# A change to a kernel

A Trainium2 kernel in Tile. Each change is traced through the code before it is run; then its result is given, and at the end why.

## The inputs

From the reference program:

~~~python
D_MODEL = 1024
BATCH = 1
SEQ = 256
DEPTH = 1
HEAD_DIM = 64
SWA_Q_HEADS = 8
SWA_KV_HEADS = 2
SWA_GROUP = SWA_Q_HEADS // SWA_KV_HEADS
WINDOW = 128
FOX_HEADS = 8
Q_BLOCK = 128
N_EXPERTS = 32
TOP_K = 4
D_FF = D_MODEL
SWIGLU_LIMIT = 7.0
SWIGLU_ALPHA = 1.702
EXPERT_BLOCK = 256
LN_EPS = 1e-5
DEEPNORM_ALPHA = (2.0 * DEPTH) ** 0.25
DEEPNORM_BETA = (8.0 * DEPTH) ** -0.25
SWA_Q_W = SWA_Q_HEADS * HEAD_DIM
SWA_KV_W = SWA_KV_HEADS * HEAD_DIM
FOX_W = FOX_HEADS * HEAD_DIM
IN_SPLITS = (SWA_Q_W, SWA_KV_W, SWA_KV_W, FOX_W, FOX_W, FOX_W, FOX_HEADS, D_MODEL, D_MODEL)
IN_WIDTH = sum(IN_SPLITS)
kernel_name = 'hybrid_swa_sink_fox_moe_deepnorm'
_drawn_inputs = setup_inputs
def setup_inputs(seed: int = 0) -> dict:
    key = jax.random.key(seed)
    ks = jax.random.split(key, 20)
    beta = DEEPNORM_BETA
    def dense(k, shape, fan_in, scale=1.0):
        return jax.random.normal(k, shape, jnp.float32) * (scale * fan_in ** -0.5)
    kin = jax.random.split(ks[0], len(IN_SPLITS))
    in_scales = (1.0, 1.0, beta, 1.0, 1.0, beta, 1.0, 1.0, 1.0)
    w_in = jnp.concatenate([dense(kin[i], (DEPTH, D_MODEL, w), D_MODEL, in_scales[i]) for i, w in enumerate(IN_SPLITS)], axis=-1)
    return {
        'x': jax.random.normal(ks[1], (BATCH, SEQ, D_MODEL), jnp.float32),
        'w_in': w_in,
        'b_forget': 2.0 + 4.0 * jax.random.uniform(ks[2], (DEPTH, FOX_HEADS), jnp.float32),
        'sink': 0.5 * jax.random.normal(ks[3], (DEPTH, SWA_KV_HEADS, SWA_GROUP), jnp.float32),
        'w_proj_swa': dense(ks[4], (DEPTH, SWA_Q_W, D_MODEL), SWA_Q_W, beta),
        'w_proj_fox': dense(ks[5], (DEPTH, FOX_W, D_MODEL), FOX_W, beta),
        'w_out': dense(ks[6], (DEPTH, D_MODEL, D_MODEL), D_MODEL, beta),
        'ln1_g': 1.0 + 0.02 * jax.random.normal(ks[7], (DEPTH, D_MODEL), jnp.float32),
        'ln1_b': 0.02 * jax.random.normal(ks[8], (DEPTH, D_MODEL), jnp.float32),
        'w_router': dense(ks[9], (DEPTH, D_MODEL, N_EXPERTS), D_MODEL),
        'b_router': 0.01 * jax.random.normal(ks[10], (DEPTH, N_EXPERTS), jnp.float32),
        'w_gate_up': dense(ks[11], (DEPTH, N_EXPERTS, D_MODEL, 2 * D_FF), D_MODEL, beta),
        'b_gate_up': 0.01 * jax.random.normal(ks[12], (DEPTH, N_EXPERTS, 2 * D_FF), jnp.float32),
        'w_down': dense(ks[13], (DEPTH, N_EXPERTS, D_FF, D_MODEL), D_FF, beta),
        'b_down': 0.01 * jax.random.normal(ks[14], (DEPTH, N_EXPERTS, D_MODEL), jnp.float32),
        'ln2_g': 1.0 + 0.02 * jax.random.normal(ks[15], (DEPTH, D_MODEL), jnp.float32),
        'ln2_b': 0.02 * jax.random.normal(ks[16], (DEPTH, D_MODEL), jnp.float32),
    }
def setup_inputs(seed=0):
    import zlib
    import numpy as np
    out = dict(_drawn_inputs(seed))
    spreads = {}
    factors = {'b_forget': 41.224,
     'sink': 24.195,
     'b_router': 6.54,
     'b_gate_up': 26.253,
     'b_down': 8.0,
     'ln2_g': 8.11,
     'ln2_b': 8.14}
    for name, (base, spread) in spreads.items():
        noise = np.random.default_rng([zlib.crc32(name.encode()), seed]).standard_normal(out[name].shape)
        drawn = base * np.exp(spread * noise) if base else spread * noise
        out[name] = __import__('jax').numpy.asarray(drawn.astype(out[name].dtype))
    for name, factor in factors.items():
        out[name] = (out[name] * factor).astype(out[name].dtype)
    return out
~~~

## The kernel

This version passes the check below. Parts that the changes do not touch are left out, as marked.

~~~python
import math
from contextlib import ExitStack
import numpy as np
import concourse.bass as bass
import concourse.tile as tile
from concourse import mybir
from concourse.bass import ds
F32 = mybir.dt.float32
F32R = mybir.dt.float32r
I32 = mybir.dt.int32
AF = mybir.ActivationFunctionType
OP = mybir.AluOpType
AX = mybir.AxisListType
ET = mybir.EngineType
PSUM = bass.MemoryType.PSUM
P = 128
D = 1024
T = 256
NE = 32
CAP = 64
NEXTRA = T // CAP - 1
NSLOT = 16
OVER = 12
REST = 10
SMALL = 20
EPS = 1e-5
ALPHA = 2.0 ** 0.25
BIG = 1.0e30
QA, KA, VA, QF, KF, VF, FL, GA, GF, WIN = 0, 512, 640, 768, 1280, 1792, 2304, 2312, 3336, 4360
def layer(tc, x, w_in, b_forget, sink, w_proj_swa, w_proj_fox, w_out, ln1_g, ln1_b, w_router, b_router,
          w_gate_up, b_gate_up, w_down, b_down, ln2_g, ln2_b, out):
    nc = tc.nc
    x, w_in, out = x[0], w_in[0], out[0]
    w_gate_up, w_down = w_gate_up[0], w_down[0]
    pe, act, dve, pool, sp = nc.tensor, nc.scalar, nc.vector, nc.gpsimd, nc.sync
    def row_bcast(ap, n):
        return bass.AP(tensor=ap.tensor, offset=ap.offset, ap=[[0, P], [1, n]])
    with ExitStack() as ctx:
        per = ctx.enter_context(tc.tile_pool(name="per", bufs=1))
        slot_of = [4, 5, 1, 0, 7, 8, 2, 3, 9, 6]
        small = ExitStack()
        slots = {i: small.enter_context(tc.tile_pool(name=f"slot{i}", bufs=1, side="right")) for i in reversed(slot_of)}
        ctx.enter_context(tc.manual_schedule())
        def slot_tile(i, dt=F32):
            return slots[i].tile([P, 4096], dt, name="w", tag="w")
        h_perm = per.tile([P, 2, 8, P], F32, name="h_perm")
        ident = per.tile([P, P], F32, name="ident")
        bT = per.tile([P, 8, 2, NE], F32, name="bT")
        iota_s = per.tile([P, CAP], F32, name="iota_s")
        posm = per.tile([P, 2, NE], F32, name="posm")
        gate = per.tile([P, 2, NE], F32, name="gate")
        novf = per.tile([1, 1], I32, name="novf")
        oexp = per.tile([1, NSLOT], I32, name="oexp")
        ooff = per.tile([P, NSLOT], F32, name="ooff")
        cnt = per.tile([P, NE], F32, name="cnt")
        ones = per.tile([P, P], F32, name="ones")
        eps = per.tile([P, 1], F32, name="eps")
        gcol = per.tile([P, 2, 8], F32, name="gcol")
        warm = per.tile([P, 1], F32, name="warm")
        tri = per.tile([P, P], F32, name="tri")
        alpha_i = per.tile([P, P], F32, name="alpha_i")
        top = per.tile([P, 2, 8], F32, name="top")
        mask = per.tile([P, 2, NE], F32, name="mask")
        sel = per.tile([P, 2, 4, NE], F32, name="sel")
        def carve(tl, state, shape):
            n = int(np.prod(shape))
            v = tl[:, state[0]:state[0] + n]
            state[0] += n
            assert state[0] <= 4096
            names = "abcd"[:len(shape)]
            if len(shape) > 1:
                v = v.rearrange("p (" + " ".join(names) + ") -> p " + " ".join(names),
                                **{k: s for k, s in zip(names, shape)})
            return v
        flip = [0]
        def evac(dst, src, scale=None):
            flip[0] ^= 1
            if flip[0]:
                act.activation(dst, src, AF.Copy, scale=1.0 if scale is None else scale)
            elif scale is None:
                dve.tensor_copy(dst, src)
            else:
                dve.tensor_scalar(dst, src, scale, None, op0=OP.mult)
        def table(func):
            act.activation(warm, eps, func)
        def split(hi, lo, src):
            act.activation(hi, src, AF.Copy)
            dve.tensor_tensor(lo, src, hi.bitcast(F32), op=OP.subtract)
        items = [("G", 0, q) for q in range(4)]
# ... lines 90 to 93 left out
        def fetch(kind, e, q, r, n=1):
            src, m = (w_gate_up, 2) if kind == "G" else (w_down, 4)
            src = src[e].rearrange("a (p c) n -> p (a c) n", c=8)[:, m * q:m * q + m * n, :]
            sp.dma_start(r.rearrange("p (c n) -> p c n", c=m * n), src)
        def fetch_last(k, r):
            src = w_down[NE - 1].rearrange("(p c) n -> p c n", c=8)[:, :, 512 * k:512 * k + 512]
            dst = r.rearrange("p (c n) -> p c n", c=8)
            cuts = (0, 2, 4, 6, 7, 8) if k else (0, 4, 6, 7, 8)
            for c0, c1 in zip(cuts, cuts[1:]):
                sp.dma_start(dst[:, c0:c1], src[:, c0:c1])
        def big_tile():
            return big[nxt[0] // 2 % 5].tile([P, 2 * 4096], F32, name="ww", tag="ww")
        def load_next(n=1):
            while n > 0 and nxt[0] < len(items):
                i = nxt[0]
                kind, e, q = items[i]
                if i < SMALL:
                    where[kind, e, q] = slot_tile(slot_of[i % 10])
                    fetch(kind, slice(e, e + 1), q, where[kind, e, q])
                    m = 1
                else:
                    if not big:
                        small.close()
                        for u in reversed(range(5)):
                            big.append(ctx.enter_context(tc.tile_pool(name=f"two{u}", bufs=1, side="right")))
                        big.reverse()
                    r = big_tile()
                    for a in range(2):
                        where[kind, e, q + a] = r[:, 4096 * a:4096 * a + 4096]
                    if i + 2 < len(items):
                        fetch(kind, slice(e, e + 1), q, r, 2)
                    else:
                        for k in range(2):
                            fetch_last(k, where[kind, e, k])
                    m = 2
                nxt[0] += m
                n -= m
# ... lines 131 to 145 left out
        with tc.tile_pool(name="hd", bufs=1) as hd:
            x_sb = hd.tile([P, 2, D], F32, name="x_sb")
            for t in range(2):
                sp.dma_start(x_sb[:, t], x[t * P:(t + 1) * P])
            wr = hd.tile([P, 8, NE], F32, name="wr")
            brt = hd.tile([P, NE], F32, name="brt")
            lnr = hd.tile([16, P], F32, name="lnr")
            SUBS = [[(KA, 128)], [(VA, 128), (FL, 8)], [(QA, 128), (QA + 256, 128)], [(QA + 128, 128), (QA + 384, 128)]]
# ... lines 154 to 156 left out
            def load_in(i):
                r = waits[i % 3 if i < 12 else i % 2]
                n = sum(m for _, m in SUBS[i])
                raws[i] = []
                o = 0
                for n0, m in SUBS[i]:
                    dst = r[:, 8 * o:8 * (o + m)].rearrange("p (c n) -> p c n", n=m)
                    sp.dma_start(dst, w_in_v[:, :, n0:n0 + m])
                    raws[i].append(dst)
                    o += m
            p2_ctx = ExitStack()
            with ExitStack() as at_ctx:
                at_pool = ExitStack()
                at = at_pool.enter_context(tc.tile_pool(name="at", bufs=1))
                pjp = at_ctx.enter_context(tc.tile_pool(name="pj", bufs=2, space=PSUM))
                scp = at_ctx.enter_context(tc.tile_pool(name="sc", bufs=3, space=PSUM))
                tpp = at_ctx.enter_context(tc.tile_pool(name="tp", bufs=3, space=PSUM))
                for i in range(3):
                    load_in(i)
                jp = kf[:, 0, :P].bitcast(I32)
                pool.iota(jp, pattern=[[1, P]], base=0, channel_multiplier=-1)
                dve.tensor_scalar(ident, jp, 0.0, None, op0=OP.is_equal)
                dve.tensor_scalar(alpha_i, ident, ALPHA, None, op0=OP.mult)
                pool.iota(iota_s, pattern=[[1, CAP]], base=1, channel_multiplier=0,
                          allow_small_or_imprecise_dtypes=True)
                dve.memset(eps, EPS)
                pool.memset(ones, 1.0)
                bfb = at.tile([P, 8], F32, name="bfb")
                sp.dma_start(bfb, row_bcast(b_forget, 8))
                snk = at.tile([P, 8], F32, name="snk")
                sp.dma_start(snk, row_bcast(sink, 8))
                dve.tensor_scalar(tri, jp, 0.0, None, op0=OP.is_ge)
                neg1 = at.tile([P, P], F32R, name="neg1")
                act.activation(neg1, ones, AF.Copy, scale=-1.0)
                odd = at.tile([P, 2], F32, name="odd")
                bgu = s8[:2 * NE, 0:1024]
                for k in range(2):
                    sp.dma_start(bgu[NE * k:NE * k + NE], b_gate_up[0][:, 1024 * k:1024 * k + 1024])
                v = at.tile([P, 2, 640], F32, name="v")
                cau = at.tile([P, 2, P], F32, name="cau")
                swa = at.tile([P, 3, P], F32, name="swa")
                dve.tensor_scalar(cau[:, 1], jp, 0.0, -BIG, op0=OP.is_gt, op1=OP.mult)
                dve.tensor_scalar(swa[:, 1], jp, 0.0, BIG, op0=OP.is_le, op1=OP.mult)
                tmp = cau[:, 0]
                dve.tensor_scalar(tmp, jp, -1.0, None, op0=OP.mult)
                for b in (0, 2):
                    dve.tensor_sub(swa[:, b], tmp, cau[:, 1])
                dve.scalar_tensor_tensor(swa[:, 1], tmp, float(P), swa[:, 1], op0=OP.add, op1=OP.add)
                dve.memset(cau[:, 0], 0.0)
                dve.tensor_reduce(odd[:, 0:1], ident[:, 1::2], axis=AX.X, op=OP.add)
                dve.tensor_reduce(odd[:, 1:2], ident[:, 0::2], axis=AX.X, op=OP.add)
                LF = at.tile([P, 2, 2, P], F32, name="S", bufs=2)
                pool.memset(LF, 0.0)
                x_v = x_sb.rearrange("p t (i c) -> p t c i", c=8)
                def turn_x(t, c0):
                    pt = (tpp if t else pjp).tile([P, 4, P], F32, name="tp" if t else "pj")
                    for c in range(4):
                        pe.transpose(pt[:, c, :], x_v[:, t, c0 + c, :], ident)
                    cs = slice(c0, c0 + 4)
                    split(xh[:, cs, t * P:(t + 1) * P], xl[:, cs, t * P:(t + 1) * P], pt)
                hls = {}
                def split_in(i, parts=(0, 1)):
                    if i >= len(SUBS):
                        return
                    n = sum(m for _, m in SUBS[i])
                    if i not in hls:
                        tl = slot_tile(1 + i % 3, F32R)
                        hls[i] = [tl[:, 8 * n * k:8 * n * (k + 1)].rearrange("p (c n) -> p c n", n=n) for k in (0, 1)]
                    for q in parts:
                        cs = slice(4 * q, 4 * q + 4)
                        for k, r in enumerate(raws[i]):
# ... lines 228 to 231 left out
                            else:
                                split(*[a[:, cs, 128 * k:128 * k + m] for a in hls[i]], r[:, cs])
                    if 1 in parts and i != 11:
                        nx = i + 3 if i < 11 else i + 2
                        if nx < len(SUBS):
                            load_in(nx)
                def projT(i, dst, scale=None):
                    hi, lo = hls[i]
                    n = hi.shape[2] // P
                    pt = pjp.tile([P, 2, T], F32, name="pj")
                    for j in range(n):
                        cs = slice(j * P, (j + 1) * P)
                        for c in range(8):
                            pe.matmul(pt[:, j, :], hi[:, c, cs], xh[:, c, :], start=c == 0, stop=False)
                            pe.matmul(pt[:, j, :], hi[:, c, cs], xl[:, c, :], start=False, stop=False)
                            pe.matmul(pt[:, j, :], lo[:, c, cs], xh[:, c, :], start=False, stop=c == 7)
                    evac(dst, pt if n > 1 else pt[:, 0], scale)
                def projN(i, dst):
                    hi, lo = hls[i]
                    n = hi.shape[2]
                    pt = pjp.tile([P, 2, 256], F32, name="pj")
                    for t in range(2):
                        ts = slice(t * P, (t + 1) * P)
                        for c in range(8):
                            pe.matmul(pt[:, t, :n], xh[:, c, ts], hi[:, c, :], start=c == 0 and t == 0, stop=False)
                            pe.matmul(pt[:, t, :n], xh[:, c, ts], lo[:, c, :], start=False, stop=False)
                            pe.matmul(pt[:, t, :n], xl[:, c, ts], hi[:, c, :], start=False, stop=c == 7 and t == 1)
                    for d, c0, c1 in dst:
                        evac(d, pt[:, :, c0:c1])
                fl = at.tile([P, 2, 8], F32, name="fl")
# ... lines 262 to 272 left out
                lf = at.tile([P, 2, 8], F32, name="lf")
                z, az, e1, u1, ln_u, d1, m1 = [at.tile([P, 2, 8], F32, name=f"lf{i}") for i in range(7)]
# ... lines 275 to 290 left out
                cum = at.tile([P, 2, 384], F32R, name="cum")
                cq = at.tile([P, 2, 8], F32, name="cq")
                def cums():
                    pt = tpp.tile([P, 2, T], F32, name="tp")
# ... lines 295 to 298 left out
                    hi = at.tile([P, 2, T], F32R, name="S", bufs=2)
                    act.activation(hi, pt, AF.Copy)
                    even = hi.bitcast(F32)
                    lo = at.tile([P, 2, T], F32, name="PT")
# ... lines 303 to 307 left out
                    pq = tpp.tile([P, 2, 8], F32, name="tp")
# ... lines 309 to 316 left out
                nsnk = at.tile([P, 8], F32, name="nsnk")
                dve.tensor_scalar(nsnk, snk, -1.0, None, op0=OP.mult)
                st, PTs = {}, {}
                PTb.append(at.tile([P, 2, 384], F32, name="PT"))
                def scores(i):
# ... lines 322 to 324 left out
                    sc = [scp.tile([P, 384], F32, name="sc") for _ in range(2)]
# ... lines 326 to 335 left out
                    S = at.tile([P, 2, 384], F32, name="S", bufs=2)
                    mx = at.tile([P, 2, 2], F32, name="mx", bufs=2)
                    sm = at.tile([P, 2, 2], F32, name="sm", bufs=2)
# ... lines 339 to 358 left out
                    if not fox:
                        es = at.tile([P, 2, 2], F32, name="es", bufs=2)
# ... lines 361 to 369 left out
                def transposes(i):
                    S, PT = st[i], PTb[i % 2]
                    for s in range(2):
                        pt = tpp.tile([P, 384], F32, name="tp")
                        for b in range(3):
                            pe.transpose(pt[:, b * P:(b + 1) * P], S[:, s, b * P:(b + 1) * P], ident)
                        act.activation(PT[:, s], pt, AF.Copy)
                    PTs[i] = PT
                def pv(i):
                    fox, j = divmod(i, 4)
                    PT = PTs[i]
                    yt = tpp.tile([P, T], F32, name="tp")
                    for b, (o0, o1, c0) in enumerate(((0, 256, 0), (128, 256, 256))):
                        for s in range(2):
                            vc = 128 + 64 * (2 * j + s) if fox else 64 * s
                            pe.matmul(yt[64 * s:64 * s + 64, o0:o1], v[:, b, vc:vc + 64],
                                      PT[:, s, c0:c0 + o1 - o0], start=b == 0, stop=b == 1)
                    split(yh[:, fox, j], yl[:, fox, j], yt)
                hl, more2 = {}, []
                def split_u(u):
                    if u >= 32:
                        return
                    w, k = divmod(u, 2)
                    src = wpa[:, w] if w < 4 else wpf[:, w - 4] if w < 8 else wo[(w - 8) // 4][:, w % 4]
                    if 4 < u < 9:
                        w_r = more[:, 1024 * (u - 5):1024 * (u - 4)].rearrange("p (k n) -> p k n", k=2)
                    elif u > 23 and u % 2 == 0:
                        if u == 24:
                            more2.append(slot_tile(9, F32R))
                        w_r = more2[0][:, 512 * (u - 24):512 * (u - 22)].rearrange("p (k n) -> p k n", k=2)
                    else:
                        w_r = p2.tile([P, 2, 512], F32R, name="w_r", bufs=5)
# ... lines 402 to 405 left out
                for i in range(10):
# ... lines 407 to 418 left out
                    if i == 0:
                        pt = tpp.tile([P, 8, 2 * NE], F32, name="tp")
                        for c in range(8):
                            pe.transpose(pt[:, c, :], bgu.rearrange("e (p c) -> e c p", c=8)[:, c, :],
                                         ident[:2 * NE, :2 * NE])
                        act.activation(bT.rearrange("p c k e -> p c (k e)"), pt, AF.Copy)
                        cums()
                        sp.dma_start(wr, w_router[0].rearrange("(c p) e -> p c e", c=8))
                        for k, g in enumerate((ln1_g, ln1_b)):
                            sp.dma_start(lnr[8 * k:8 * k + 8], g[0].rearrange("(c p) -> c p", c=8))
                            sp.dma_start(gcol[:, k], g[0].rearrange("(p c) -> p c", c=8))
                        sp.dma_start(brt, row_bcast(b_router, NE))
                        load_next(2)
                    if i == 7:
                        wpa, wpf = [slot_tile(n).rearrange("p (u n) -> p u n", n=D) for n in (1, 0)]
                        wps = w_proj_swa[0].rearrange("(k j p) n -> k p j n", k=2, p=64)
                        for k in range(2):
                            sp.dma_start(wpa[64 * k:64 * k + 64], wps[k])
                        sp.dma_start(wpf, w_proj_fox[0].rearrange("(j p) n -> p j n", p=P))
                    if i > 7:
                        if i == 8:
                            wo = [slot_tile(2 + k).rearrange("p (u n) -> p u n", n=D) for k in range(2)]
                        sp.dma_start(wo[i - 8], w_out[0].rearrange("(k c p) n -> k p c n", p=P, k=2)[i - 8])
                    if i == 8:
                        at_pool.close()
                        p2 = p2_ctx.enter_context(tc.tile_pool(name="p2", bufs=1))
# ... lines 445 to 452 left out
            xp = ctx.enter_context(tc.tile_pool(name="xp", bufs=2, space=PSUM))
            gp = ctx.enter_context(tc.tile_pool(name="gp", bufs=2, space=PSUM))
            accp = ctx.enter_context(tc.tile_pool(name="acc", bufs=1, space=PSUM))
            def acc_tiles():
                return [[accp.tile([P, 512], F32, name=f"acc{t}{k}") for k in range(2)] for t in range(2)]
            wb = hd.tile([P, 8, NE], F32, name="wb")
            gnat = hd.tile([P, 2, 8], F32, name="gnat")
            sums = hd.tile([P, 2, NE], F32, name="sums")
            lower = acc_tiles()
            banks = {(0, n0): lower[n0 // 2][n0 % 2] for n0 in range(4)}
            for i in range(2):
                banks[1, i] = gp.tile([P, 512], F32, name="G")
                banks[1, 2 + i] = xp.tile([P, 512], F32, name="X")
            def mix_lo(n0):
                ns = slice(2 * n0, 2 * n0 + 2)
                dve.tensor_tensor(xl[:, ns], raw_f[:, ns], xh[:, ns].bitcast(F32), op=OP.subtract)
            for n, u in enumerate((*range(13), 14, 13, 15)):
                br, j, half = u // 8, u % 8 // 2, u % 2
                hi, lo = hl[u]
                for n0 in (2 * half, 2 * half + 1):
                    pt = banks[br, n0].rearrange("p (i t) -> p i t", t=T)
                    for i in range(2):
                        cs = slice((2 * (n0 % 2) + i) * P, (2 * (n0 % 2) + i + 1) * P)
                        pe.matmul(pt[:, i, :], hi[:, cs], yh[:, br, j, :], start=j == 0 and i == 0, stop=False)
                        pe.matmul(pt[:, i, :], hi[:, cs], yl[:, br, j, :], start=False, stop=False)
                        pe.matmul(pt[:, i, :], lo[:, cs], yh[:, br, j, :], start=False, stop=j == 3 and i == 1)
                    if j == 3:
                        ns = slice(2 * n0, 2 * n0 + 2)
                        if br == 0:
                            dve.tensor_mul(raw_a[:, ns], raw_a[:, ns], pt)
                        else:
                            dve.tensor_mul(raw_f[:, ns], raw_f[:, ns], pt)
                            dve.tensor_add(raw_f[:, ns], raw_f[:, ns], raw_a[:, ns])
                            act.activation(xh[:, ns], raw_f[:, ns], AF.Copy)
                            if n0:
                                mix_lo(n0 - 1)
# ... lines 489 to 495 left out
            mv = hd.tile([P, 2, 2], F32, name="mv")
            stt = [hd.tile([P, 2, 6], F32, name=f"stt{t}") for t in range(2)]
            rs = hd.tile([P, 2], F32, name="rs")
            nm = hd.tile([P, 2], F32, name="nm")
            OH0 = hd.tile([P, 2, 2, CAP], F32, name="OH0")
            tix = hd.tile([P, 2, 8], mybir.dt.uint32, name="tix")
            iota_e = hd.tile([P, NE], F32, name="iota_e")
            lgN = hd.tile([P, 2, NE], F32, name="lgN")
            shf = hd.tile([P, 2, NE], F32, name="shf")
            pool.iota(iota_e, pattern=[[1, NE]], base=0, channel_multiplier=0, allow_small_or_imprecise_dtypes=True)
            def out_proj(c, t, k):
                ts = slice(t * P, (t + 1) * P)
                hi, lo = hl[16 + 2 * c + k]
                for a, w in ((xh, hi), (xh, lo), (xl, hi)):
                    pe.matmul(po[t][k], a[:, c, ts], w, start=c == 0 and a is xh and w is hi, stop=c == 7 and a is xl)
            def residual(t, k):
                ks = slice(512 * k, 512 * k + 512)
                dve.scalar_tensor_tensor(r[:, t, ks], r[:, t, ks], ALPHA, po[t][k], op0=OP.mult, op1=OP.add)
                dve.bn_stats(stt[t][:, k], r[:, t, ks])
                if k:
                    dve.bn_aggr(mv[:, t], stt[t])
                    act.activation(rs[:, t:t + 1], mv[:, t, 1:2], AF.Sqrt, bias=eps)
            def shift(t):
                dve.reciprocal(rs[:, t:t + 1], rs[:, t:t + 1])
                dve.scalar_tensor_tensor(nm[:, t:t + 1], mv[:, t, 0:1], -1.0, rs[:, t:t + 1], op0=OP.mult, op1=OP.mult)
                dve.scalar_tensor_tensor(shf[:, t], sums[:, 0], nm[:, t:t + 1], sums[:, 1], op0=OP.mult, op1=OP.add)
            def normed(t):
                for k in range(2):
                    act.activation(h_perm[:, t].rearrange("p c i -> p i c")[:, 64 * k:64 * k + 64],
                                   r[:, t, 512 * k:512 * k + 512].rearrange("p (i c) -> p i c", c=8),
                                   AF.Identity, bias=nm[:, t:t + 1], scale=rs[:, t:t + 1])
            hT = {}
            def turn(t, k, eng):
                pt = gp.tile([P, 4, P], F32, name="G")
                for c in range(4):
                    pe.transpose(pt[:, c, :], r[:, t, (4 * k + c) * P:(4 * k + c + 1) * P], ident)
                hT[t, k] = p2.tile([P, 4, P], F32, name="hT", bufs=2)
                if eng is act:
                    act.activation(hT[t, k], pt, AF.Copy)
                else:
                    dve.tensor_copy(hT[t, k], pt)
            lg = {}
            def logits(t, k):
                if k == 0:
                    lg[t] = accp.tile([P, NE], F32, name="acc00")
                for c in range(4):
                    pe.matmul(lg[t], hT[t, k][:, c, :], wr[:, 4 * k + c, :], start=k + c == 0, stop=k == 1 and c == 3)
            def choice(t):
                dve.scalar_tensor_tensor(lgN[:, t], lg[t], rs[:, t:t + 1], shf[:, t], op0=OP.mult, op1=OP.add)
                dve.max(top[:, t], lgN[:, t])
                dve.max_index(tix[:, t], top[:, t], lgN[:, t])
                shp = [P, 4, NE]
                dve.tensor_tensor(sel[:, t], iota_e[:, None, :].to_broadcast(shp),
                                  tix[:, t, :4, None].to_broadcast(shp), op=OP.is_equal)
                dve.tensor_reduce(mask[:, t], sel[:, t].rearrange("p k e -> p e k"), axis=AX.X, op=OP.add)
            def positions(t):
                pt = accp.tile([P, NE], F32, name="acc01")
                if t:
                    pe.matmul(pt, ones, mask[:, 0], start=True, stop=False)
                pe.matmul(pt, tri, mask[:, t], start=not t, stop=True)
                dve.tensor_mul(posm[:, t], pt, mask[:, t])
                dve.tensor_tensor(OH0[:, t], iota_s[:, None, :].to_broadcast([P, 2, CAP]),
                                  posm[:, t, 0:2, None].to_broadcast([P, 2, CAP]), op=OP.is_equal)
            def gather0(t, h):
                for c in range(4):
                    pe.matmul(pg[h][:, c, :], h_perm[:, t, 4 * h + c, :], OH0[:, t].rearrange("p a s -> p (a s)"),
                              start=t == 0 and c == 0, stop=t == 1 and c == 3)
            for c in range(4):
# ... lines 564 to 567 left out
                if c == 0:
                    pt = gp.tile([P, 16], F32, name="G")
                    pe.transpose(pt, lnr, ident[:16, :16])
                    act.activation(gnat.rearrange("p k c -> p (k c)"), pt, AF.Copy)
                    dve.tensor_tensor(wb, wr, gnat[:, 1, :, None].to_broadcast([P, 8, NE]), op=OP.mult)
                    dve.tensor_tensor(wr, wr, gnat[:, 0, :, None].to_broadcast([P, 8, NE]), op=OP.mult)
                    for k, w in enumerate((wr, wb)):
                        dve.tensor_reduce(sums[:, k], w.rearrange("p c e -> p e c"), axis=AX.X, op=OP.add)
                if c == 2:
                    pt = gp.tile([P, 2 * NE], F32, name="G")
                    pe.matmul(pt, ones, sums.rearrange("p k e -> p (k e)"), start=True, stop=True)
                    act.activation(sums.rearrange("p k e -> p (k e)"), pt, AF.Copy)
                    dve.tensor_add(sums[:, 1], sums[:, 1], brt)
            for c in range(4, 8):
# ... lines 582 to 605 left out
            pg = [xp.tile([P, 4, 2 * CAP], F32, name="X") for _ in range(2)]
# ... lines 607 to 616 left out
            positions(1)
            gather0(1, 0)
            gather0(1, 1)
            acc = acc_tiles()
            p2_ctx.close()
        with tc.tile_pool(name="mo", bufs=1) as mo:
            ln1 = [mo.tile([P, D], F32, name="rows"), mo.tile([P, D], F32, name="G_sb")]
            act.dma_start(ln1[0], row_bcast(ln1_g, D))
            act.dma_start(ln1[1], row_bcast(ln1_b, D))
            for _ in range(2):
                mo.tile([P, 4, 2, CAP], F32, name="tb", bufs=2)
            xTs, GTs, aTs, Ds = {}, {}, {}, {}
            NB = NEXTRA * NE
            lst = mo.tile([P, 2, NSLOT], F32, name="lst")
            def overflow_list():
                w = mo.tile([P, 5, NB], F32, name="aT", bufs=2)
                incl, ovf, hit, num = w[:, 0], w[:, 1], w[:, 2], w[:, 3:5]
                nth = mo.tile([P, 1], F32, name="nth")
                found = mo.tile([P, 2], F32, name="found")
                pool.iota(nth, pattern=[[0, 1]], base=1, channel_multiplier=1, allow_small_or_imprecise_dtypes=True)
                pool.iota(num[:, 0], pattern=[[0, NEXTRA], [1, NE]], base=0, channel_multiplier=0,
                          allow_small_or_imprecise_dtypes=True)
                pool.iota(num[:, 1], pattern=[[CAP, NEXTRA], [0, NE]], base=CAP, channel_multiplier=0,
                          allow_small_or_imprecise_dtypes=True)
                for b in range(NEXTRA):
                    dve.tensor_scalar(ovf[:, NE * b:NE * b + NE], cnt, float(CAP * (b + 1)), None, op0=OP.is_gt)
                dve.tensor_tensor_scan(incl, ones[:, :NB], ovf, 0.0, op0=OP.mult, op1=OP.add)
                dve.tensor_copy(novf, incl[0:1, NB - 1:NB])
                dve.scalar_tensor_tensor(hit, incl, nth, ovf, op0=OP.is_equal, op1=OP.mult)
                dve.tensor_mul(num, num, hit[:, None, :].to_broadcast([P, 2, NB]))
                dve.tensor_reduce(found, num, axis=AX.X, op=OP.add)
                shp = [P, 2, NSLOT]
                dve.tensor_tensor(lst, ident[:, None, :NSLOT].to_broadcast(shp), found[:, :, None].to_broadcast(shp),
                                  op=OP.mult)
            def overflow_offsets():
                pt = xp.tile([P, 2, NSLOT], F32, name="X")
                pe.matmul(pt, ones, lst, start=True, stop=True)
                dve.tensor_copy(oexp, pt[0:1, 0])
                act.activation(ooff, pt[:, 1], AF.Copy)
            def onehot(g):
                OH = mo.tile([P, 2, 2, CAP], F32, name="OH")
                shp = [P, 2, 2, CAP]
                dve.tensor_tensor(OH, iota_s[:, None, None, :].to_broadcast(shp),
                                  posm[:, :, 2 * g:2 * g + 2, None].to_broadcast(shp), op=OP.is_equal)
                return OH
            def gather(g, OH, c0):
                if c0 == 0:
                    xTs[g] = mo.tile([P, 8, 2, CAP], F32, name="xTe", bufs=2)
                pt = xp.tile([P, 4, 2 * CAP], F32, name="X")
                for c in range(4):
                    for t in range(2):
                        pe.matmul(pt[:, c, :], h_perm[:, t, c0 + c, :], OH[:, t].rearrange("p a s -> p (a s)"),
                                  start=t == 0, stop=t == 1)
                dve.tensor_copy(xTs[g][:, c0:c0 + 4].rearrange("p c a s -> p c (a s)"), pt)
            def weighted(pos, gcol):
                OHg = mo.tile([P, 2, 2, CAP], F32, name="OHg")
                for t in range(2):
                    dve.tensor_scalar(OHg[:, t], iota_s[:, None, :].to_broadcast([P, 2, CAP]), pos[:, t],
                                      gcol[:, t], op0=OP.is_equal, op1=OP.mult)
                return OHg
            def paired(e):
                OHg = mo.tile([P, 2, 2, CAP], F32, name="OHg")
                for i in range(2):
                    for t in range(2):
                        dve.tensor_scalar(OHg[:, t, i], iota_s, posm[:, t, e + i:e + i + 1], gate[:, t, e + i:e + i + 1],
                                          op0=OP.is_equal, op1=OP.mult)
                return OHg
            def scatter(OHg):
                GT = mo.tile([P, T], F32, name="GT", bufs=2)
                pt = xp.tile([P, T], F32, name="X")
                for t in range(2):
                    pe.transpose(pt[:, t * P:(t + 1) * P], OHg[:, t].rearrange("p k s -> p (k s)"), ident)
                act.activation(GT, pt, AF.Copy)
                return GT
            def up_proj(xT_e, weights):
                G = [gp.tile([P, 512], F32, name="G") for _ in range(2)]
                for c in range(8):
                    if c % 2 == 0:
                        w = weights("G", c // 2).rearrange("p (c n) -> p c n", c=2)
                    for hf in range(2):
                        for k in range(2):
                            n0 = k * 1024 + hf * 512
                            pe.matmul(G[hf][64 * k:64 * k + 64, :], xT_e[:, c, :], w[:, c % 2, n0:n0 + 512],
                                      start=c == 0, stop=c == 7)
                G_sb = mo.tile([P, 8, P], F32, name="G_sb")
                for hf in range(2):
                    dst = G_sb.rearrange("q c p -> q p c")[:, 64 * hf:64 * hf + 64]
                    src = G[hf].rearrange("q (p c) -> q p c", c=8)
                    if hf:
                        dve.tensor_copy(dst, src)
                    else:
                        act.activation(dst, src, AF.Copy)
                return G_sb
            def swiglu(G_sb, bias):
                aT = mo.tile([P, 8, CAP], F32, name="aT", bufs=2)
                for c0 in (0, 4):
                    pt = xp.tile([P, 4, 2, CAP], F32, name="X")
                    for c in range(4):
                        pe.transpose(pt[:, c].rearrange("p k s -> p (k s)"), G_sb[:, c0 + c, :], ident)
                    tb = mo.tile([P, 4, 2, CAP], F32, name="tb", bufs=2)
                    sg = mo.tile([P, 4, CAP], F32, name="sg", bufs=2)
                    dve.tensor_tensor(tb, pt, bias[:, c0:c0 + 4, :, None].to_broadcast([P, 4, 2, CAP]), op=OP.add)
                    dve.tensor_scalar(tb, tb, 7.0, None, op0=OP.min)
                    act.activation(sg, tb[:, :, 0, :], AF.Sigmoid, scale=1.702)
                    dve.tensor_scalar(tb[:, :, 1, :], tb[:, :, 1, :], -7.0, 1.0, op0=OP.max, op1=OP.add)
                    dve.tensor_mul(tb[:, :, 1, :], tb[:, :, 1, :], tb[:, :, 0, :])
                    dve.tensor_mul(aT[:, c0:c0 + 4], tb[:, :, 1, :], sg)
                return aT
            def down(aT, weights):
                pt = xp.tile([P, 512], F32, name="X")
                for c in range(8):
                    if c % 4 == 0:
                        w = weights("D", c // 4).rearrange("p (c n) -> p c n", c=4)
                    for k in range(2):
                        pe.matmul(pt[64 * k:64 * k + 64, :], aT[:, c, :], w[:, c % 4, k * 512:(k + 1) * 512],
                                  start=c == 0, stop=c == 7)
                return pt
            def halves(pt):
                D_sb = mo.tile([P, 512], F32, name="D_sb")
                act.activation(D_sb[:, :256], pt[:, :256], AF.Copy)
                dve.tensor_copy(D_sb[:, 256:], pt[:, 256:])
                return D_sb
            def stacked(dst, pt):
                n = dst.shape[1] // 2
                act.activation(dst[:, :n], pt[0][:64, :n], AF.Copy)
                dve.tensor_copy(dst[:, n:], pt[1][64:, :n])
            def combine(GT, D_sb, first=False):
                for t in range(2):
                    for k in range(2):
                        r = slice(64 * k, 64 * k + 64)
                        pe.matmul(acc[t][k], GT[r, t * P:(t + 1) * P], D_sb[r, :], start=first, stop=False)
            def overflow():
                w2 = big_tile()
                ws = [w2[:, 4096 * i:4096 * i + 4096] for i in range(2)]
                with tc.For_i(0, n_ov, 1) as i:
                    e = nc.values_load(oexp[0:1, ds(i, 1)], engines=(ET.SP, ET.DVE), min_val=0, max_val=NE - 1)
                    def weights(kind, q):
                        fetch(kind, ds(e, 1), q, ws[q % 2])
                        return ws[q % 2]
                    pos = mo.tile([P, 2, 1], F32, name="opos")
                    gcol = mo.tile([P, 2, 1], F32, name="ogate")
                    bcol = mo.tile([P, 8, 2], F32, name="obias")
                    dve.tensor_tensor(pos, posm[:, :, ds(e, 1)], ooff[:, None, ds(i, 1)].to_broadcast([P, 2, 1]),
                                      op=OP.subtract)
                    dve.tensor_copy(gcol, gate[:, :, ds(e, 1)])
                    dve.tensor_copy(bcol[:, :, :, None], bT[:, :, :, ds(e, 1)])
                    OH = mo.tile([P, 2, CAP], F32, name="sg", bufs=2)
                    xT_e = mo.tile([P, 8, P], F32, name="G_sb")[:, :, :CAP]
                    for t in range(2):
                        dve.tensor_scalar(OH[:, t], iota_s, pos[:, t], None, op0=OP.is_equal)
                    pt = xp.tile([P, 8, CAP], F32, name="X")
                    for c in range(8):
                        for t in range(2):
                            pe.matmul(pt[:, c, :], h_perm[:, t, c, :], OH[:, t], start=t == 0, stop=t == 1)
                    dve.tensor_copy(xT_e, pt)
                    aT = swiglu(up_proj(xT_e, weights), bcol)
                    GT = scatter(weighted(pos, gcol))
                    combine(GT, halves(down(aT, weights)))
            def ln2_rows(rows):
                gb = h_perm.rearrange("p t c i -> p t (c i)")
                for a in range(2):
                    for k in range(2):
                        cs = slice(512 * k, 512 * k + 512)
                        pt = xp.tile([P, 512], F32, name="X")
                        pe.matmul(pt, ones[NE * a:NE * a + 1, :], rows[NE * a:NE * a + 1, cs], start=True, stop=True)
                        act.activation(gb[:, a, cs], pt, AF.Copy)
                return gb
            xTs[0] = mo.tile([P, 8, 2, CAP], F32, name="xTe", bufs=2)
            for c in range(8):
                dst, src = xTs[0][:, c].rearrange("p a s -> p (a s)"), pg[c // 4][:, c % 4]
                if c < 4:
                    dve.tensor_scalar(dst, src, gcol[:, 0, c:c + 1], gcol[:, 1, c:c + 1], op0=OP.mult, op1=OP.add)
                else:
                    act.activation(dst, src, AF.Identity, scale=gcol[:, 0, c:c + 1], bias=gcol[:, 1, c:c + 1])
            gx = mo.tile([P, 2, 4], F32, name="gx")
            gs = mo.tile([P, 2], F32, name="gs")
# ... lines 793 to 797 left out
            for t in range(2):
                dve.tensor_scalar(gx[:, t], gx[:, t], gs[:, t:t + 1], None, op0=OP.mult)
                dve.tensor_mul(sel[:, t], sel[:, t], gx[:, t, :, None].to_broadcast([P, 4, NE]))
                dve.tensor_reduce(gate[:, t], sel[:, t].rearrange("p k e -> p e k"), axis=AX.X, op=OP.add)
            for a, op in ((0, OP.mult), (1, OP.add)):
                for t in range(2):
                    dve.tensor_tensor(h_perm[:, t], h_perm[:, t], ln1[a].rearrange("p (i c) -> p c i", c=8), op=op)
            b_dn = mo.tile([NE, D], F32, name="rows")
            act.dma_start(b_dn, b_down[0])
            last = NE - 1
            hv = h_perm.rearrange("p t c i -> p t i c")
            for e in range(NE):
                g = e // 2
                if e < last - 1:
                    OHg = weighted(posm[:, :, e:e + 1], gate[:, :, e:e + 1])
                if e % 2 == 0 and e + 2 <= last:
                    OH = onehot(g + 1)
                if e == last - 1:
                    GTs[e] = scatter(paired(e))
                    gb = ln2_rows(rows)
                G_sb = up_proj(xTs[g][:, :, e % 2, :], lambda kind, q: where[kind, e, q])
                load_next({2: 0, 3: 10, OVER: 2}.get(e, 4))
                if e == REST:
                    pt = xp.tile([P, T], F32, name="X")
                    for t in range(2):
                        pe.transpose(pt[:NE, t * P:(t + 1) * P], gate[:, t], ident)
                    gateT = mo.tile([NE, T], F32, name="sg", bufs=2)
                    act.activation(gateT, pt[:NE], AF.Copy)
                    for t in range(2):
                        for k in range(2):
                            pe.matmul(acc[t][k], alpha_i, hv[:, t, 64 * k:64 * k + 64, :], start=False, stop=False)
                    for t in range(2):
                        for k in range(2):
                            pe.matmul(acc[t][k], gateT[:, t * P:(t + 1) * P], b_dn[:, k * 512:(k + 1) * 512],
                                      start=False, stop=False)
                    rows = mo.tile([NE + 1, D], F32, name="rows")
                    act.dma_start(rows[0:1], ln2_g)
                    act.dma_start(rows[NE:], ln2_b)
                if e < last - 1:
                    GTs[e] = scatter(OHg)
                if 2 * (g + 1) <= last:
                    gather(g + 1, OH, 4 * (e % 2))
                if e == last - 1:
                    pair = mo.tile([P, D], F32, name="rows")
                aTs[e] = swiglu(G_sb, bT[:, :, :, e])
                if e == last:
                    table(AF.Sqrt)
                if e:
                    pt = down(aTs[e - 1], lambda kind, q: where[kind, e - 1, q])
                    load_next(0 if e == 2 else 2)
                    if e < last:
                        combine(GTs[e - 1], halves(pt), e == 1)
                    else:
                        stacked(pair[:64], [pt, pt])
                if e == 0:
                    pt = xp.tile([P, NE], F32, name="X")
                    for t in range(2):
                        pe.matmul(pt, ones, mask[:, t], start=t == 0, stop=t == 1)
                    act.activation(cnt, pt, AF.Copy)
                    overflow_list()
                if e == OVER:
                    overflow_offsets()
                    n_ov = nc.values_load(novf, min_val=0, max_val=NSLOT - 1)
                    with tc.If(n_ov > 0):
                        overflow()
                    load_next(2)
            y = big_tile()[:, :2 * D].rearrange("p (t n) -> p t n", t=2)
            mv = mo.tile([P, 2, 2], F32, name="mv2")
            rs = mo.tile([P, 2], F32, name="rs2")
            nm = mo.tile([P, 1], F32, name="nm2")
            stt = mo.tile([P, 2, 2, 6], F32, name="stt2")
            cs = [slice(512 * k, 512 * k + 512) for k in range(2)]
            def stats(t, k):
                dve.bn_stats(stt[:, t, k], acc[t][k])
                if k == 1:
                    dve.bn_aggr(mv[:, t], stt[:, t])
                    act.activation(rs[:, t:t + 1], mv[:, t, 1:2], AF.Sqrt, bias=eps)
            def half_down(k, pt, c0, c1):
                w = where["D", last, k].rearrange("p (c n) -> p c n", c=8)
                for c in range(c0, c1):
                    for j in range(2):
                        pe.matmul(pt[j][64 * j:64 * j + 64, :256], aTs[last][:, c, :], w[:, c, 256 * j:256 * j + 256],
                                  start=c == 0, stop=c == 7)
                if c1 == 8:
                    stacked(pair[64:, 512 * k:512 * k + 512], pt)
            def pair_combine(k):
                for t in range(2):
                    pe.matmul(acc[t][k], GTs[last - 1][:, t * P:(t + 1) * P], pair[:, 512 * k:512 * k + 512],
                              start=False, stop=True)
            half_down(0, [gp.tile([P, 512], F32, name="G") for _ in range(2)], 0, 8)
            pt = [xp.tile([P, 512], F32, name="X") for _ in range(2)]
# ... lines 889 to 894 left out
            def scaled(t, k):
                dve.scalar_tensor_tensor(y[:, t, cs[k]], acc[t][k], mv[:, t, 0:1], gb[:, 0, cs[k]],
                                         op0=OP.subtract, op1=OP.mult)
            def shifted(t, k):
                dve.scalar_tensor_tensor(y[:, t, cs[k]], y[:, t, cs[k]], rs[:, t:t + 1], gb[:, 1, cs[k]],
                                         op0=OP.mult, op1=OP.add)
                sp.dma_start(out[t * P:(t + 1) * P, cs[k]], y[:, t, cs[k]])
            stats(0, 1)
            stats(1, 1)
            dve.reciprocal(rs[:, 0:1], rs[:, 0:1])
            dve.scalar_tensor_tensor(nm, mv[:, 0, 0:1], -1.0, rs[:, 0:1], op0=OP.mult, op1=OP.mult)
            act.activation(y[:, 0, cs[1]], acc[0][1], AF.Identity, bias=nm, scale=rs[:, 0:1])
            for a, op in ((0, OP.mult), (1, OP.add)):
                pool.tensor_tensor(y[:, 0, cs[1]], y[:, 0, cs[1]], gb[:, a, cs[1]], op=op)
            scaled(0, 0)
            dve.reciprocal(rs[:, 1:2], rs[:, 1:2])
# ... lines 911 to 915 left out
_INS = ['x', 'w_in', 'b_forget', 'sink', 'w_proj_swa', 'w_proj_fox', 'w_out', 'ln1_g', 'ln1_b', 'w_router', 'b_router',
        'w_gate_up', 'b_gate_up', 'w_down', 'b_down', 'ln2_g', 'ln2_b']
_OUTS = [((1, T, D), 'float32')]
def kernel(**inputs):
# ... lines 920 to 926 left out
    for name in _INS:
        a = _np.ascontiguousarray(inputs[name])
        arrays[f"in_{name}_dram"] = a
        args.append(nc.dram_tensor(f"in_{name}_dram", a.shape, _mybir.dt.from_np(a.dtype), kind="ExternalInput").ap())
    for i, (shape, dtype) in enumerate(_OUTS):
        dt = _mybir.dt.from_np(_np.dtype(dtype))
        args.append(nc.dram_tensor(f"out_{i}_dram", shape, dt, kind="ExternalOutput").ap())
# ... lines 934 to 938 left out
~~~

## The check

Each version is built for the chip and then run in the instruction-level simulator with its race detector on. The run must end, and the outputs must be finite and agree with the reference within bounds. A version can fail by a data race, a semaphore race, a deadlock, NaN or inf, wrong values, a read of memory that it has not written, or a refusal by the build. The simulator fills memory that was never written with NaN and refuses most reads of bytes that still belong to an earlier tile. Tile gives a tile its slot at its first write; tiles of one tag take their slots in the order in which the code first writes them, while other ready work may be reordered; a deadlock over slots is found when the kernel is built.

## Change 1, to the kernel above

~~~diff
--- before.py
+++ after.py
@@ -59,6 +59,7 @@
         warm = per.tile([P, 1], F32, name="warm")
         tri = per.tile([P, P], F32, name="tri")
         alpha_i = per.tile([P, P], F32, name="alpha_i")
+        gb = per.tile([P, 2, D], F32, name="gb")
         top = per.tile([P, 2, 8], F32, name="top")
         mask = per.tile([P, 2, NE], F32, name="mask")
         sel = per.tile([P, 2, 4, NE], F32, name="sel")
@@ -428,6 +429,8 @@
                             sp.dma_start(lnr[8 * k:8 * k + 8], g[0].rearrange("(c p) -> c p", c=8))
                             sp.dma_start(gcol[:, k], g[0].rearrange("(p c) -> p c", c=8))
                         sp.dma_start(brt, row_bcast(b_router, NE))
+                        sp.dma_start(gb[:, 0], row_bcast(ln1_g, D))
+                        sp.dma_start(gb[:, 1], row_bcast(ln1_b, D))
                         load_next(2)
                     if i == 7:
                         wpa, wpf = [slot_tile(n).rearrange("p (u n) -> p u n", n=D) for n in (1, 0)]
@@ -620,9 +623,9 @@
             acc = acc_tiles()
             p2_ctx.close()
         with tc.tile_pool(name="mo", bufs=1) as mo:
-            ln1 = [mo.tile([P, D], F32, name="rows"), mo.tile([P, D], F32, name="G_sb")]
-            act.dma_start(ln1[0], row_bcast(ln1_g, D))
-            act.dma_start(ln1[1], row_bcast(ln1_b, D))
+            b_dn = mo.tile([NE, D], F32, name="rows")
+            act.dma_start(b_dn, b_down[0])
+            mo.tile([P, 8, P], F32, name="G_sb")
             for _ in range(2):
                 mo.tile([P, 4, 2, CAP], F32, name="tb", bufs=2)
             xTs, GTs, aTs, Ds = {}, {}, {}, {}
@@ -773,14 +776,12 @@
                     GT = scatter(weighted(pos, gcol))
                     combine(GT, halves(down(aT, weights)))
             def ln2_rows(rows):
-                gb = h_perm.rearrange("p t c i -> p t (c i)")
                 for a in range(2):
                     for k in range(2):
                         cs = slice(512 * k, 512 * k + 512)
                         pt = xp.tile([P, 512], F32, name="X")
                         pe.matmul(pt, ones[NE * a:NE * a + 1, :], rows[NE * a:NE * a + 1, cs], start=True, stop=True)
                         act.activation(gb[:, a, cs], pt, AF.Copy)
-                return gb
             xTs[0] = mo.tile([P, 8, 2, CAP], F32, name="xTe", bufs=2)
             for c in range(8):
                 dst, src = xTs[0][:, c].rearrange("p a s -> p (a s)"), pg[c // 4][:, c % 4]
@@ -801,9 +802,7 @@
                 dve.tensor_reduce(gate[:, t], sel[:, t].rearrange("p k e -> p e k"), axis=AX.X, op=OP.add)
             for a, op in ((0, OP.mult), (1, OP.add)):
                 for t in range(2):
-                    dve.tensor_tensor(h_perm[:, t], h_perm[:, t], ln1[a].rearrange("p (i c) -> p c i", c=8), op=op)
-            b_dn = mo.tile([NE, D], F32, name="rows")
-            act.dma_start(b_dn, b_down[0])
+                    dve.tensor_tensor(h_perm[:, t], h_perm[:, t], gb[:, a].rearrange("p (i c) -> p c i", c=8), op=op)
             last = NE - 1
             hv = h_perm.rearrange("p t c i -> p t i c")
             for e in range(NE):
@@ -814,9 +813,12 @@
                     OH = onehot(g + 1)
                 if e == last - 1:
                     GTs[e] = scatter(paired(e))
-                    gb = ln2_rows(rows)
                 G_sb = up_proj(xTs[g][:, :, e % 2, :], lambda kind, q: where[kind, e, q])
                 load_next({2: 0, 3: 10, OVER: 2}.get(e, 4))
+                if e > 1 and e != OVER + 1:
+                    combine(GTs[e - 2], Ds[e - 2], e == 2)
+                if e == REST + 1:
+                    ln2_rows(rows)
                 if e == REST:
                     pt = xp.tile([P, T], F32, name="X")
                     for t in range(2):
@@ -846,7 +848,7 @@
                     pt = down(aTs[e - 1], lambda kind, q: where[kind, e - 1, q])
                     load_next(0 if e == 2 else 2)
                     if e < last:
-                        combine(GTs[e - 1], halves(pt), e == 1)
+                        Ds[e - 1] = halves(pt)
                     else:
                         stacked(pair[:64], [pt, pt])
                 if e == 0:
@@ -857,6 +859,7 @@
                     overflow_list()
                 if e == OVER:
                     overflow_offsets()
+                    combine(GTs[e - 1], Ds[e - 1])
                     n_ov = nc.values_load(novf, min_val=0, max_val=NSLOT - 1)
                     with tc.If(n_ov > 0):
                         overflow()
~~~

### Trace

1. The hunks in order.
 - `per` gains `gb` [P, 2, D] F32, 8192 bytes per partition.
 - Trip `i == 0` of the head gains two `sp.dma_start` row broadcasts of `ln1_g` and `ln1_b` into `gb`.
 - `mo` drops the two `ln1` tiles and their `act` loads. `b_dn` (tag `rows`) becomes the first tile, and one `G_sb` tile is made and never written.
 - `ln2_rows` writes the new `gb` instead of a view of `h_perm` and returns nothing.
 - The first layer norm's scale and shift read `gb[:, a]`; the later `b_dn` lines go.
 - In the expert loop, `ln2_rows` moves from e = 30 to e = 11. `combine(GTs[e - 2], Ds[e - 2], e == 2)` follows `up_proj` for e > 1 except e = 13.
 - The old combine becomes `Ds[e - 1] = halves(pt)`.
 - At e = 12, `combine(GTs[e - 1], Ds[e - 1])` comes before the overflow `If`.

2. Does `gb` fit? The printed `per` tiles sum to about 14816 bytes and the ten slots to 163840, so 178656. The printed `hd` tiles add about 13152, giving 191808. `p2` adds `w_r` 5 x 4096 and `hT` 2 x 2048, 24576, giving 216384 before the change. That already exceeds 208 KiB (212992). The Trainium skill gives 224 KiB active per partition, with about 208 left if the DMA scratch is reserved. The passing code therefore cannot be living under 212992, unless its pools overlap in a way that is not printed. With `gb` the sum is 224576 against 229376, leaving 4800 bytes.

3. The other two phases, in bytes. `at` sums to about 21440, so 191808 + 21440 + 8192 = 221440. `mo` sums to about 33310, so 178656 + 33310 + 8192 = 220158. Both are under 229376. The construction of the builder object and some tiles are left out, so the limit actually in force is not shown. This stays a risk without a demonstrated overflow.

4. Who writes `gb` before its first read? `sp.dma_start(gb[:, 0], row_bcast(ln1_g, D))` and its partner fill all 128 partitions and both halves. The destination rows are 1024 elements and the broadcast source is the one the removed `act` loads used. The first read is `gb[:, a].rearrange("p (i c) -> p c i", c=8)`, of shape [P, 8, 128], matching `h_perm[:, t]`. Tile orders the read behind the DMA on the same tile. The loads wait for no slot.

5. Does moving `ln2_rows` to e = 11 overwrite live data? `rows` is loaded at e = 10 by `act.dma_start(rows[0:1], ln2_g)` and `rows[NE:]`, partitions 0 and 32. The matmuls read `ones[NE * a:NE * a + 1, :]` and `rows[NE * a:NE * a + 1, cs]`, the same partitions. The old contents of `gb` were last read before the loop by the DVE `tensor_tensor`, so those bytes are free by then. `h_perm` is no longer written, so the gathers up to e = 29 and the overflow gather at e = 12 still find the activations. The four `X` tiles turn over two banks through `act.activation(gb[:, a, cs], pt, AF.Copy)`, and ACT needs nothing later from PE to do so.

6. The `rows` tag, one buffer: first writes run `b_dn`, `rows`, `pair`. `b_dn` is last read by the bias matmuls at e = 10, before the `rows` DMAs. `rows` is last read at e = 11, and `pair` is first written at e = 31 by `stacked(pair[:64], [pt, pt])`. The never-written `G_sb` takes no slot, since a slot comes at first write.

7. Is each expert combined exactly once? e = 2 takes 0, with start set. e = 3 takes 1, and so on; e = 12 takes 10 after `up_proj` and 11 near its end. e = 13 is skipped; e = 14 takes 12; e = 31 takes 29. Expert 30 goes through `pair[:64]` and `GTs[last - 1]`, and 31 through `pair[64:]`. The e = 2 combine is the first accumulation into the four `acc` banks. Its `start` touches each bank once, because k selects both the bank and the row half. The alpha and bias matmuls at e = 10 come afterwards with `start=False`. By the Trainium skill matmuls complete in program order, so that clear comes first.

8. `D_sb`, one buffer. At e = 1 `halves` writes Ds[0]. At e = 2 the PE reads it in `combine(GTs[0], Ds[0], True)` before `halves` writes Ds[1]. A middle trip, e = 20, reads Ds[18] and then writes Ds[19]. At e = 12 the sequence is read 10, write 11, read 11, after which the loop in `overflow()` may write its own `D_sb`. e = 13 writes Ds[12] with nothing outstanding. At e = 31 Ds[29] is read and `halves` is not called.

9. `GT`, two buffers. At e = 2 combine reads GT 0, then `scatter(OHg)` writes GT 2 in its slot. At e = 12 GT 10 is released before GT 12 is written. GT 11 is released by the added combine, so the overflow `scatter` has that slot while GT 12 remains live. e = 13 then uses the spare slot.

10. The exception is e = 30: `GTs[e] = scatter(paired(e))` stands before `up_proj`, while `combine(GTs[28], Ds[28])` stands after it. GT 28 and GT 29 hold both slots. Is this a cycle? ACT stops at `act.activation(GT, pt, AF.Copy)` until PE has read GT 28. Ahead of that read PE has two transposes and `up_proj(30)`. The transposes need `OHg`, written by DVE, and one `X` bank. `up_proj(30)` needs `xTs[15]`, finished in trip 29, and two `G` banks freed by the e = 29 evacuations, which are earlier on ACT and DVE. Its weights come through SP into tiles freed by earlier PE reads.

11. Continuing that trip: `Ds[28]` was written during e = 29, earlier on both evacuating engines. So nothing PE needs sits behind the blocked ACT copy. PE reaches combine 28, frees the slot, and ACT continues to the `G_sb` copy. First writes of `GT` stay in order 28, 29, 30. This is a stall rather than a loop, provided ready PE work may be emitted past the waiting ACT write.

12. At the tail `scaled` and `shifted` read `gb[:, 0, cs[k]]` and `gb[:, 1, cs[k]]`, the [P, 2, D] layout of the old view, now filled since e = 11. The Pool operations read `gb` in SBUF, legal for that engine. `stats` reads `acc` after `pair_combine`; the few lines between are left out but unchanged.

13. Forecast: dataflow, accumulation counts and single-buffer reuse all come out consistent. Two risks remain: the 8 KiB growth against a limit not printed, and the GT write at e = 30 ahead of the release of GT 28. The latter is the riskiest new access; it is closed by PE's path `up_proj(30)` to `combine(GTs[28], Ds[28])`, which waits on no later ACT work. A pass is the likelier outcome, with a build-time slot deadlock or lack of space as the alternatives.

Verdict before the run: it passes the check (chance of passing: 66 in 100).

### Result

The version passed the check. It also gave the right result on a Trainium2 chip.

## Why change 1 passed

A near version deadlocked:

~~~text
DeadlockException: Deadlock detected!
Tile GT_3908 (needed by I-3784, BassTileConditionalBlock from kernel.py::862) is waiting for a slot of tag 'GT' (without tag= or offset=, a tile's tag is its name) of pool 'mo' (bufs=2); all of that tag's slots are held by GT_3589, GT_3701.
If the tiles on a line above must be live at the same time, raise bufs= for their tag or give some of them another tag.
  line 935, in kernel: with _tile.TileContext(nc) as tc:
~~~

From that version to this one (the hunks that bear on the fault; 5 others are left out):

~~~diff
--- before.py
+++ after.py
@@ -818,6 +816,6 @@
                 G_sb = up_proj(xTs[g][:, :, e % 2, :], lambda kind, q: where[kind, e, q])
                 load_next({2: 0, 3: 10, OVER: 2}.get(e, 4))
-                if e > 1:
-                    combine(GTs[e - 2], Ds[e - 2])
+                if e > 1 and e != OVER + 1:
+                    combine(GTs[e - 2], Ds[e - 2], e == 2)
                 if e == REST + 1:
                     ln2_rows(rows)
@@ -859,4 +860,5 @@
                 if e == OVER:
                     overflow_offsets()
+                    combine(GTs[e - 1], Ds[e - 1])
                     n_ov = nc.values_load(novf, min_val=0, max_val=NSLOT - 1)
                     with tc.If(n_ov > 0):
~~~

The easiest place to break is the overflow block at `e == OVER`. Inside `overflow()`, `scatter(weighted(pos, gcol))` needs a `GT` slot, and that tag has `bufs=2`. By then `combine(GTs[e - 2], Ds[e - 2], e == 2)` has released expert 10's tile, but experts 11 and 12 would hold both slots. The added `combine(GTs[e - 1], Ds[e - 1])` reads expert 11's tile before `tc.If(n_ov > 0)`, so one slot is free. `e != OVER + 1` stops expert 11 from being added twice.

The near version lacks both lines and reads expert 11's tile only in trip 13, behind the If. The message says a `BassTileConditionalBlock` needs GT_3908 while GT_3589 and GT_3701 hold both slots, likely experts 11 and 12. Tile schedules an If as one discrete unit. The later combine accumulates into the same `acc` tiles as the block's combine, so it likely cannot move ahead of it. The block waits for the slot and the slot's last reader waits behind the block. The rule comes from the code's order and the message. `D_sb`, with one buffer, would likely have been blocked the same way (not run). In the old kernel `combine(GTs[e - 1], halves(pt), e == 1)` ran in trip 12 before the If, which protected it.

The trace in hindsight. The forecast was right. Step 9 decided it: it saw that "GT 11 is released by the added combine", and step 8 covered the same for `D_sb`. Step 13's ranking is weaker: it put the `GT` write at e = 30 first, whereas the near version, with that same late combine, is reported stuck at the conditional block.

Recounting gives 14816, 13152, 24576 and 21440 bytes for `per`, `hd`, `p2` and `at` with 32-byte padding. `mo` comes to 33344 against "about 33310", which changes nothing.

The result settles two doubts for the build: `gb` fits, and the wait at e = 30 is no cycle. Steps 2 and 3 rested on printed tiles alone; step 11 assumed that ready PE work may pass the waiting write.

To carry over. When a change delays the reader of a rotating tile past a Tile `If`, count the tag's slots still held at the block against those the block's body writes, and check that enough holders have their last reader before the block to leave the body its slots (here expert 12's tile stays held across the block and expert 11's does not).
